# A change to a kernel

A Trainium2 kernel in raw Bass. Each change is traced through the code before it is run; then its result is given, and at the end why.

## The inputs

From the reference program:

~~~python
D_MODEL = 1024
BATCH = 1
SEQ = 1024
DEPTH = 1
DEC_BATCH = 8
DEC_SEQ = 8
PAST_LEN = 8192
PAGE_SIZE = 128
D_CONV = D_MODEL
CONV_W = 3
GLA_HEADS = 4
GLA_DK = D_MODEL // 2
GLA_DV = D_MODEL
DK_HEAD = GLA_DK // GLA_HEADS
DV_HEAD = GLA_DV // GLA_HEADS
GATE_RANK = 16
GATE_NORMALIZER = 16.0
GLA_CHUNK = 64
D_IN = 3 * D_CONV + 2 * GLA_DK + 2 * GLA_DV + GATE_RANK + 2 * D_MODEL
N_EXPERTS = 64
TOP_K = 8
N_GROUPS = 8
TOPK_GROUPS = 4
D_EXPERT = D_MODEL // 4
D_SHARED = D_MODEL // 4
ROUTED_SCALE = 2.5
MOE_BLOCK = 128
EPS = 1e-6
kernel_name = "hybrid_conv_gla_moe_adaln_step"
_drawn_inputs = setup_inputs
def setup_inputs(seed: int = 0) -> dict:
    key = jax.random.key(seed)
    ks = jax.random.split(key, 32)
    def nrm(k, shape, s):
        return jax.random.normal(k, shape, jnp.float32) * s
    D = D_MODEL
    return {
        "x_prompt": nrm(ks[0], (BATCH, SEQ, D), 1.0),
        "x_sample": nrm(ks[1], (DEC_BATCH, DEC_SEQ, D), 1.0),
        "state_conv": nrm(ks[2], (DEPTH, DEC_BATCH, CONV_W - 1, D_CONV), 1.0),
        "state_gla": nrm(ks[3], (DEPTH, DEC_BATCH, GLA_HEADS, DK_HEAD, DV_HEAD), 0.5),
        "c_prompt": nrm(ks[4], (BATCH, D), 1.0),
        "c_sample": nrm(ks[5], (DEC_BATCH, D), 1.0),
        "w_ada": nrm(ks[6], (DEPTH, D, 6 * D), 0.5 * D ** -0.5),
        "b_ada": nrm(ks[7], (DEPTH, 6 * D), 0.02),
        "norm1_w": 1.0 + nrm(ks[8], (DEPTH, D), 0.02),
        "w_in": nrm(ks[9], (DEPTH, D, D_IN), D ** -0.5),
        "conv_w": nrm(ks[10], (DEPTH, CONV_W, D_CONV), CONV_W ** -0.5),
        "w_gk": nrm(ks[11], (DEPTH, GATE_RANK, GLA_DK), GATE_RANK ** -0.5),
        "b_gk": nrm(ks[12], (DEPTH, GLA_DK), 0.02),
        "gla_norm_w": 1.0 + nrm(ks[13], (DEPTH, DV_HEAD), 0.02),
        "w_out_conv": nrm(ks[14], (DEPTH, D_CONV, D), D_CONV ** -0.5),
        "w_out_gla": nrm(ks[15], (DEPTH, GLA_DV, D), GLA_DV ** -0.5),
        "w_o": nrm(ks[16], (DEPTH, D, D), D ** -0.5),
        "norm2_w": 1.0 + nrm(ks[17], (DEPTH, D), 0.02),
        "router_w": nrm(ks[18], (DEPTH, D, N_EXPERTS), D ** -0.5),
        "router_bias": nrm(ks[19], (DEPTH, N_EXPERTS), 0.01),
        "we_gate": nrm(ks[20], (DEPTH, N_EXPERTS, D, D_EXPERT), D ** -0.5),
        "we_up": nrm(ks[21], (DEPTH, N_EXPERTS, D, D_EXPERT), D ** -0.5),
        "we_down": nrm(ks[22], (DEPTH, N_EXPERTS, D_EXPERT, D), D_EXPERT ** -0.5),
        "ws_gate": nrm(ks[23], (DEPTH, D, D_SHARED), D ** -0.5),
        "ws_up": nrm(ks[24], (DEPTH, D, D_SHARED), D ** -0.5),
        "ws_down": nrm(ks[25], (DEPTH, D_SHARED, D), D_SHARED ** -0.5),
        "final_norm_w": 1.0 + nrm(ks[26], (D,), 0.02),
    }
def setup_inputs(seed=0):
    import zlib
    import numpy as np
    out = dict(_drawn_inputs(seed))
    spreads = {}
    factors = {'b_gk': 6.33, 'gla_norm_w': 5.314, 'final_norm_w': 2.775}
    for name, (base, spread) in spreads.items():
        noise = np.random.default_rng([zlib.crc32(name.encode()), seed]).standard_normal(out[name].shape)
        drawn = base * np.exp(spread * noise) if base else spread * noise
        out[name] = __import__('jax').numpy.asarray(drawn.astype(out[name].dtype))
    for name, factor in factors.items():
        out[name] = (out[name] * factor).astype(out[name].dtype)
    return out
~~~

## The kernel

This version passes the check below. Parts that the changes do not touch are left out, as marked.

~~~python
from contextlib import ExitStack
import numpy as np
import concourse.bass as bass
from concourse import mybir
# ... lines 5 to 10 stand in the diff
P = 128
D = 1024
KD = D // P
TP = 1024
NB, LS = 8, 8
TS = NB * LS
T = TP + TS
NT = TP // P
HEADS, DK, DV = 4, 128, 256
CH = 64
RANK = 16
E, GROUPS, TOPG, TOPK = 64, 8, 4, 8
EG = E // GROUPS
FE = 256
SCALE_R = 2.5
EPS = 1e-6
B_ = 128
NBLK = (T * TOPK + E * (B_ - 1) + B_ - 1) // B_
NSLOT = NBLK * B_
PIECES = [(0, 384), (384, 384), (768, 320)]
C_B, C_C, C_H, C_Q, C_K, C_V, C_G, C_Z = 0, D, 2 * D, 3 * D, 3 * D + 512, 4 * D, 5 * D, 6 * D
C_UA, C_UB = 6 * D + RANK, 7 * D + RANK
SW = 384
V_ADA, V_N1, V_N2, V_CONV, V_BGK, V_GNW, V_END = 0, 48, 56, 64, 88, 92, 94
SH1, SC1, G1, SH2, SC2, G2 = range(6)
BIG = 1e30
CW = 3
def tok(t):
# ... lines 39 to 41 left out
        self.sem, self.base, self.n, self.outer = sem, 0, 0, None
# ... lines 43 to 53 left out
class Chain(Tally):
    def __init__(self, eng, sem):
        super().__init__(sem)
        self.eng = eng
    def step(self, ins):
        self.mark(ins)
        self.eng.wait_ge(self.sem, self.value())
# ... lines 61 to 75 left out
def build(nc, a, o):
    ctx = ExitStack()
    with ctx:
        early = []
        def sem(name):
            early.append(nc.alloc_semaphore(name))
            return early[-1]
        def maker(stack):
            return lambda name, shape, dt=F32: stack.enter_context(nc.sbuf_tensor(name, shape, dt))
        sb = maker(ctx)
        acc = [ctx.enter_context(nc.psum_tensor(f"acc{i}", [P, 3, 512], F32)) for i in range(2)]
        side = [ctx.enter_context(nc.psum_tensor(f"side{i}", [P, 512], F32)) for i in range(2)]
        xT_d = nc.dram_tensor("xT_d", [KD, P, T], F32, kind="Internal").ap()
        h2_d = nc.dram_tensor("h2_d", [T, D], F32, kind="Internal").ap()
        base_d = nc.dram_tensor("base_d", [T, D], F32, kind="Internal").ap()
        tok_d = nc.dram_tensor("tok_d", [NSLOT, 1], F32, kind="Internal").ap()
        g2_d = nc.dram_tensor("g2_d", [2, P, D], F32, kind="Internal").ap()
        y_d = nc.dram_tensor("y_d", [NSLOT, D], F32, kind="Internal").ap()
        ident = sb("ident", [P, P])
        ones = sb("ones", [P, P])
        eps = sb("eps", [P, 1])
        vec = sb("vec", [P, V_END])
        mod = sb("mod", [P, 6 * KD, NB + 1])
        amp = sb("amp", [P, 2, KD, NB + 1])
# ... lines 100 to 106 stand in the diff
        g.ident, g.ones, g.eps, g.vec, g.mod, g.amp = ident, ones, eps, vec, mod, amp
        with ExitStack() as mix:
            sm = maker(mix)
            g.hT = sm("hT", [P, KD, T])
            g.ogT = sm("ogT", [P, KD, T])
            g.stT = sm("stT", [P, KD, 16])
# ... lines 113 to 124 left out
class Norm:
    def __init__(self, g, tag, which, src, dst, sq, rst):
        self.g, self.which, self.src, self.dst, self.sq, self.rst = g, which, src, dst, sq, rst
# ... lines 128 to 136 left out
    def act(self, eng, src_ready):
        g = self.g
        for k in range(KD):
            eng.wait_ge(*src_ready(k))
            if k >= 2:
                eng.wait_ge(self.sq_used, k - 1)
            g.nc.scalar.activation(self.sq[k % 2][:, 0:T], self.src[:, k, :], ACT.Square).then_inc(self.sq_ready, 1)
        eng.wait_ge(self.sq_used, KD)
        for d, s in zip(flat2(self.rst[:, 0:T]), slot2(g.acc[1])):
            g.nc.scalar.activation(d, s, ACT.Sqrt, scale=1.0 / D, bias=g.eps[:]).then_inc(self.root, 1)
    def act_prompt(self, eng):
        g = self.g
        for k in range(KD):
            eng.wait_ge(self.scaled, k + 1)
# ... lines 151 to 153 left out
    def pe(self, eng):
        g = self.g
        for k in range(KD):
            eng.wait_ge(self.sq_ready, k + 1)
# ... lines 158 to 161 left out
    def dve(self, eng):
        g = self.g
        eng.wait_ge(self.root, 2)
        g.nc.vector.reciprocal(self.rst[:, 0:T], self.rst[:, 0:T]).then_inc(self.inv, 1)
        eng.wait_ge(self.inv, 1)
# ... lines 167 to 169 left out
    def dve_sample(self, eng):
        g = self.g
        v = self.dst[:, :, TP:T].rearrange("p k (b t) -> p k b t", b=NB)
        eng.wait_ge(self.scaled, KD)
# ... lines 174 to 176 left out
        eng.wait_ge(self.sample1, 1)
        g.nc.vector.tensor_tensor(v, v, sh, ALU.add).then_inc(self.sample2, 1)
    def wait_done(self, eng):
        eng.wait_ge(self.prompt, KD)
        eng.wait_ge(self.sample2, 1)
def stage1(g):
    nc, a, sem = g.nc, g.a, g.sem
    NSLAB = 6 * D // SW
    JS = SW // P
    with ExitStack() as st:
        sb = g.maker(st)
# ... lines 188 to 199 left out
        x_in = [sem(f"x_in{i}") for i in range(2)]
# ... lines 201 to 215 left out
        def _(pool):
            pool.memset(g.ident[:], 0.0).then_inc(const0, 1)
# ... lines 218 to 223 left out
        def _(sp):
# ... lines 225 to 230 left out
            for _, lo, hi, src in rows:
                sp.dma_start(vrow[lo:hi, :], src).then_inc(rows_in, 16)
# ... lines 233 to 235 left out
            with sp.Fori(0, NT // 2) as i:
                for u in range(2):
                    sp.wait_ge(x_turned, i * 2)
                    sp.dma_start(xin[u][:], xp[0, bass.ds(i * (2 * P) + u * P, P), :]).then_inc(x_in[u], 16)
            sp.wait_ge(x_turned, NT - 1)
            sp.dma_start(xin[0][0:TS, :], xs.rearrange("b t d -> (b t) d")).then_inc(x_in[0], 16)
            w = a["w_ada"][0].rearrange("(k p) f -> p k f", p=P)
            with sp.Fori(0, NSLAB // 2) as i:
                for u in range(2):
                    sp.wait_ge(ada_used[u], i)
                    sp.dma_start(g.slab[u][:], w[:, :, bass.ds(i * (2 * SW) + u * SW, SW)]).then_inc(ada_in[u], 16)
# ... lines 247 to 250 left out
        def _(pe):
# ... lines 252 to 259 left out
            def turn(u, n):
                out = g.acc[u][:, 0:2, :].rearrange("p a (b c) -> p (a b) c", b=4)
                for k in range(KD):
                    mm = nc.tensor.transpose(out[:, k, 0:n], xin[u][0:n, k * P:(k + 1) * P], g.ident[0:n, 0:n])
                mm.then_inc(x_turned, 1)
            with pe.Fori(0, NT // 2) as i:
                for u in range(2):
                    pe.wait_ge(x_in[u], i * 16 + 16)
                    pe.wait_ge(x_copied, i * 2)
                    turn(u, P)
            pe.wait_ge(x_in[0], 16 * (NT // 2 + 1))
# ... lines 271 to 285 left out
        def _(act):
            act.wait_ge(rowsT, 1)
            nc.scalar.activation(csig[:], g.side[0][:, 128:200], ACT.Sigmoid).then_inc(csig_ready, 1)
# ... lines 289 to 292 left out
        def _(dve):
# ... lines 294 to 299 left out
            def copy(u, at, n):
                src = g.acc[u][:, 0:2, :].rearrange("p a (b c) -> p (a b) c", b=4)
                nc.vector.tensor_copy(xT[:, :, at], src[:, :, 0:n]).then_inc(x_copied, 1)
# ... lines 303 to 313 left out
            nc.vector.tensor_tensor(g.mod[:], g.side[1][:, 0:6 * KD * (NB + 1)].rearrange("p (j b) -> p j b", b=NB + 1),
                                    g.vec[:, V_ADA:V_N1].unsqueeze(2).to_broadcast([P, 6 * KD, NB + 1]),
                                    ALU.add).then_inc(mod_ready, 1)
            dve.wait_ge(mod_ready, 1)
            for w, (seg, v) in enumerate(((SC1, V_N1), (SC2, V_N2))):
                nc.vector.scalar_tensor_tensor(out=g.amp[:, w], in0=g.mod[:, seg * KD:(seg + 1) * KD, :], scalar=1.0,
                                               in1=g.vec[:, v:v + KD].unsqueeze(2).to_broadcast([P, KD, NB + 1]),
                                               op0=ALU.add, op1=ALU.mult).then_inc(amp_ready, 1)
# ... lines 322 to 336 left out
def stage2(g):
    nc, a, sem, o = g.nc, g.a, g.sem, g.o
# ... lines 339 to 342 left out
    with ExitStack() as st:
        sb = g.maker(st)
# ... lines 345 to 354 left out
        km = sb("km", [TS, NB, DK])
        v = sb("v", [P, NT + 1, DV])
        S = sb("S", [P, 2, DV])
        s0 = sb("s0", [P, NB, DV])
        scm = sb("scm", [P, P])
        rmask = sb("rmask", [P, T])
        maskp = sb("maskp", [P, P])
        masks = sb("masks", [TS, TS])
        seqm = sb("seqm", [TS, NB])
        consts0 = sem("c2_0")
        consts = sem("c2")
        z_in = sem("z_in")
        zT_ready = sem("zT_ready")
        slab_in = [sem(f"slab_in{i}") for i in range(2)]
        wgk_in, s0_in = sem("wgk_in"), sem("s0_in")
        prod = sem("prod")
        free = [sem(f"free{i}") for i in range(2)]
        side_done = sem("side_done")
# ... lines 373 to 391 left out
        def _(pool):
# ... lines 393 to 399 left out
            for k, (m, w, n) in enumerate(((maskp, CH, P), (masks, LS, TS))):
                v3 = m[:].rearrange("p (b t) -> p b t", t=w)
                pool.affine_select(out=v3, in_=v3, compare_op=ALU.is_ge, fill=0.0, base=0,
                                   pattern=[[w, n // w], [1, w]], channel_multiplier=-1).then_inc(consts0, 1)
                pool.wait_ge(consts0, 5 + k)
                pool.affine_select(out=v3, in_=v3, compare_op=ALU.is_ge, fill=0.0, base=0,
                                   pattern=[[-w, n // w], [0, w]], channel_multiplier=1).then_inc(consts, 1)
            pool.affine_select(out=seqm[:], in_=seqm[:], compare_op=ALU.is_ge, fill=0.0, base=0,
                               pattern=[[-LS, NB]], channel_multiplier=1).then_inc(consts0, 1)
            pool.wait_ge(consts0, 7)
            pool.affine_select(out=seqm[:], in_=seqm[:], compare_op=ALU.is_ge, fill=0.0, base=LS - 1,
                               pattern=[[LS, NB]], channel_multiplier=-1).then_inc(consts, 1)
            with pool.Fori(0, HEADS) as h:
                pool.wait_ge(gla_v, h * NSTEP + NSTEP)
                pool.dma_start(o["gla_p"][0, 0, bass.ds(h, 1)].rearrange("h p v -> p (h v)"), S[:, 0, :]).then_inc(s_out, 16)
                pool.dma_start(o["gla_s"][0, :, bass.ds(h, 1)].rearrange("b h p v -> p (b h) v"), s0[:]).then_inc(s_out, 16)
            pool.wait_ge(s_out, 32 * HEADS)
        @blk.sync
        def _(sp):
            sp.dma_start(wz[:], w_in[:, :, C_Z:C_Z + RANK]).then_inc(z_in, 16)
            with sp.Fori(0, HEADS) as h:
                def slab(s, cols):
                    at = 0
                    for c, n in cols:
                        sp.dma_start(g.slab[s % 2][:, :, at:at + n], w_in[:, :, bass.ds(c, n)]).then_inc(slab_in[s % 2], 16)
                        at += n
                sp.wait_ge(prod, h * NBL)
                sp.dma_start(wgk[:], a["w_gk"][0][:, bass.ds(h * DK, DK)]).then_inc(wgk_in, 16)
# ... lines 428 to 431 left out
                sp.dma_start(s0[:], a["state_gla"][0, :, bass.ds(h, 1)].rearrange("b h p v -> p (b h) v")).then_inc(s0_in, 16)
# ... lines 433 to 544 left out
        def _(act):
            ch = Chain(act, ach)
            with act.Fori(0, HEADS) as h:
# ... lines 548 to 570 left out
                for kind, x, y in events:
# ... lines 572 to 577 left out
                    if kind == "gla" and (y[0] == "second" or y == ("sample", 0)):
# ... lines 579 to 581 left out
                        src = g.side[1][:, 0:2 * P].rearrange("p (e c) -> p e c", e=2)[:, :, 0:n]
# ... lines 583 to 593 left out
        def _(dve):
# ... lines 595 to 601 left out
            with dve.Fori(0, HEADS) as h:
# ... lines 603 to 636 left out
                for r in range(5):
                    dve.wait_ge(side_done, h * 8 + r + 1)
                    src = g.side[r % 2][:].rearrange("p (u v) -> p u v", u=2)
# ... lines 640 to 644 left out
                for r in range(3):
                    dve.wait_ge(side_done, h * 8 + 6 + r)
                    src = g.side[(r + 1) % 2][:].rearrange("p (u v) -> p u v", u=4)
# ... lines 648 to 724 left out
def stage3(g):
    nc, a, sem, o = g.nc, g.a, g.sem, g.o
# ... lines 727 to 732 left out
    with ExitStack() as st:
        sb = g.maker(st)
# ... lines 735 to 750 left out
        def _(sp):
# ... lines 752 to 756 left out
            with sp.Fori(0, 2) as i:
                for u in range(2):
                    sp.wait_ge(prod, i * PER + (PROD1 - 2 + 2 * u))
                    sp.dma_start(g.slab[u][:, :, 0:2 * P], w_o[:, :, bass.ds(i * (4 * P) + u * 2 * P, 2 * P)]).then_inc(slab_in[u], 16)
                    for r in range(2):
                        sp.wait_ge(x1_done[r], i * 2 + u)
                        sp.dma_start(xb[r][:], g.xT_d[bass.ds(i * 4 + (2 * u + r), 1)].rearrange("k p t -> p (k t)")).then_inc(xb_in[r], 16)
# ... lines 764 to 811 left out
        def _(dve):
# ... lines 813 to 815 left out
            with dve.Fori(0, KD) as j:
# ... lines 817 to 823 left out
                V.tensor_tensor(merged[:, bass.ds(j, 1), :].rearrange("p k t -> p (k t)"), t1[:], t2[:], ALU.add).then_inc(merged_done, 1)
            with dve.Fori(0, 2) as i:
                for u in range(2):
                    for r in range(2):
# ... lines 828 to 841 left out
                        V.tensor_tensor(d3[2], xs[:, r, :].rearrange("p (b t) -> p b t", b=NB), x3[2], ALU.add).then_inc(x1_done[r], 1)
# ... lines 843 to 846 left out
def stage4(g):
    nc, a, sem = g.nc, g.a, g.sem
    x1T, h2T = g.hT, g.ogT
    with ExitStack() as st:
        sb = g.maker(st)
# ... lines 852 to 863 left out
        bnum = sb("bnum", [P, 2])
# ... lines 865 to 870 left out
        eq = sb("eq", [P, GROUPS, GROUPS])
        gr = sb("gr", [P, GROUPS])
        gmk = sb("gmk", [P, GROUPS])
        goff = sb("goff", [P, GROUPS])
        cm = sb("cm", [P, E])
        v8 = sb("v8", [P, 8])
        mr = sb("mr", [P, E])
        wsum = sb("wsum", [P, 1])
        wrec = sb("wrec", [P, 1])
        sel = sb("sel", [P, NT + 1, E])
        wn = sb("wn", [P, NT + 1, E])
        od = sb("od", [P, NT + 1, E])
        cnt_i = sb("cnt_i", [P, E], I32)
        nb_i = sb("nb_i", [P, E], I32)
        nb = sb("nb", [P, E])
        pend = sb("pend", [P, E])
        pst = sb("pst", [P, E])
# ... lines 888 to 894 stand in the diff
        gx_ready = sem("gx_ready")
        g2_mm, g2_done, g2_out = sem("g2_mm"), sem("g2_done"), sem("g2_out")
        sh_mm = sem("sh_mm")
        sh_sig, sh_v = sem("sh_sig"), sem("sh_v")
        x_mm, y_mm, h_mm, l_mm = sem("x_mm"), sem("y_mm"), sem("h_mm"), sem("l_mm")
# ... lines 900 to 906 left out
        be_done, be_mm, row_done = sem("be_done"), sem("be_mm"), sem("row_done")
# ... lines 908 to 912 left out
        def _(sp):
            sp.dma_start(g.slab[0][:, :, 0:FE], a["ws_gate"][0].rearrange("(k p) f -> p k f", p=P)).then_inc(w_in, 16)
            sp.dma_start(g.slab[1][:, :, 0:FE], a["ws_up"][0].rearrange("(k p) f -> p k f", p=P)).then_inc(w_in, 16)
            sp.dma_start(wsd[:], a["ws_down"][0].rearrange("(k p) f -> p k f", p=P)).then_inc(w_in, 16)
            sp.dma_start(rw[:], a["router_w"][0].rearrange("(k p) f -> p k f", p=P)).then_inc(w_in, 16)
            sp.dma_start(rb[:], a["router_bias"].to_broadcast([P, E])).then_inc(w_in, 16)
            sp.wait_ge(g2_done, 2)
            sp.dma_start(g.g2_d.rearrange("w p d -> p w d"), g2[:]).then_inc(g2_out, 16)
            for t in range(NTT):
                s, n = tok(t)
                sp.wait_ge(ht_done, 2 * t + 2)
                sp.dma_start(g.h2_d[s:s + n, :], ht[t % 2][0:n, :]).then_inc(ht_out[t % 2], 16)
                sp.wait_ge(bt_add, t + 1)
                sp.dma_start(g.base_d[s:s + n, :], bt[t % 2][0:n, :]).then_inc(bt_out[t % 2], 16)
            sp.wait_ge(tok_out, 16 * NTT * TOPK)
            table = g.tok_d.rearrange("(b s) o -> b (s o)", s=B_)
            sp.dma_start(trow[0][:], table[0:P, :]).then_inc(tok_in, 16)
            sp.dma_start(trow[1][0:NBLK - P, :], table[P:NBLK, :]).then_inc(tok_in, 16)
# ... lines 931 to 935 left out
        def _(pool):
# ... lines 937 to 945 left out
            pool.iota(bnum[:], pattern=[[P, 2]], base=0, channel_multiplier=1, allow_small_or_imprecise_dtypes=True).then_inc(c1, 1)
# ... lines 947 to 950 left out
            for t in range(NTT):
                n = tok(t)[1]
                for k in range(TOPK):
                    pool.indirect_dma_start(out=g.tok_d, out_offset=bass.IndirectOffsetOnAxis(ap=g.dest8[0:n, t, k:k + 1], axis=0),
                                            in_=tokid[0:n, t:t + 1], in_offset=None).then_inc(tok_out, 16)
            pool.wait_ge(tok_out, 16 * NTT * TOPK)
        @blk.tensor
        def _(pe):
            M = nc.tensor.matmul
# ... lines 960 to 977 left out
            for t in range(NTT):
# ... lines 979 to 983 left out
                mm.then_inc(x_mm, 1)
# ... lines 985 to 989 left out
                mm.then_inc(y_mm, 1)
                for i in range(2):
# ... lines 992 to 995 left out
                    mm.then_inc(h_mm, 1)
                pe.wait_ge(sc_ready, t)
                for k in range(KD):
                    mm = M(g.acc[1][0:n, 2, 0:E], h2T[:, k, s:s + n], rw[:, k, :], start=(k == 0), stop=(k == KD - 1))
# ... lines 1000 to 1003 left out
            for t in range(NTT):
                out = g.acc[0][:, t // NT, (t % NT) * E:(t % NT + 1) * E]
                M(out, below[:], sel[:, t, :], start=True, stop=(t == 0))
                for q in range(t):
                    M(out, g.ones[:], sel[:, q, :], start=False, stop=(q == t - 1))
            for t in range(NTT):
# ... lines 1010 to 1017 stand in the diff
            nc.tensor.transpose(g.side[0][:, P:NBLK], trow[1][0:NBLK - P, :], g.ident[0:NBLK - P, 0:NBLK - P]).then_inc(tok_mm, 1)
        @blk.scalar
        def _(act):
            for e in range(2):
                act.wait_ge(sh_mm, 2 * e + 1)
                if e == 1:
                    act.wait_ge(sh_v, 2)
                for d, s in zip(flat2(t1[:]), slot2(g.acc[0])):
                    x = nc.scalar.activation(d, s, ACT.Sigmoid)
                x.then_inc(sh_sig, 1)
            for t in range(NTT):
                s, n = tok(t)
                for i in range(2):
                    act.wait_ge(h_mm, 2 * t + 1 + i)
                    if t >= 2 and i == 0:
                        act.wait_ge(ht_out[t % 2], 16 * (t // 2))
                    nc.scalar.activation(ht[t % 2][0:n, i * 512:(i + 1) * 512], g.side[i][0:n, :], ACT.Copy).then_inc(ht_done, 1)
# ... lines 1035 to 1037 left out
                nc.scalar.activation(sc[0:n, :], g.acc[1][0:n, 2, 0:E], ACT.Sigmoid).then_inc(sc_ready, 1)
        @blk.vector
        def _(dve):
            V = nc.vector
            ch = Chain(dve, dch)
            V.tensor_copy(gx[:, :, 0:P], g.mod[:, G2 * KD:, 0:1].to_broadcast([P, KD, P])).then_inc(gx_ready, 1)
            V.tensor_copy(gx[:, :, P:].rearrange("p k (b t) -> p k b t", b=NB),
                          g.mod[:, G2 * KD:, 1:NB + 1].unsqueeze(3).to_broadcast([P, KD, NB, LS])).then_inc(gx_ready, 1)
# ... lines 1046 to 1064 left out
            for t in range(NTT):
# ... lines 1066 to 1070 left out
                dve.wait_ge(y_mm, t + 1)
                V.tensor_tensor(b, g.acc[1][0:n, 0:2, :].rearrange("p a c -> p (a c)"), g2[0:n, w, :], ALU.mult).then_inc(bt_mul, 1)
                dve.wait_ge(bt_mul, t + 1)
                dve.wait_ge(x_mm, t + 1)
                V.tensor_tensor(b, g.acc[0][0:n, 0:2, :].rearrange("p a c -> p (a c)"), b, ALU.add).then_inc(bt_add, 1)
# ... lines 1076 to 1106 left out
            ch.step(V.tensor_scalar(cnt_i[:], g.acc[0][:, 2, 0:E], float(B_ - 1), None, ALU.add))
            ch.step(V.tensor_scalar(nb_i[:], cnt_i[:], 7, None, ALU.arith_shift_right))
            ch.step(V.tensor_copy(nb[:], nb_i[:]))
            ch.step(V.tensor_tensor_scan(pend[:], g.ones[:, 0:E], nb[:], 0.0, ALU.mult, ALU.add))
            ch.step(V.tensor_tensor(pst[:], pend[:], nb[:], ALU.subtract))
            ch.step(V.tensor_scalar(pst[:], pst[:], float(B_), None, ALU.mult))
            V.tensor_tensor(dest[:, 0:NT, :], g.acc[0][:, 0, :].rearrange("p (t e) -> p t e", t=NT),
                            pst[:].unsqueeze(1).to_broadcast([P, NT, E]), ALU.add)
            ch.step(V.tensor_tensor(dest[:, NT, :], g.acc[0][:, 1, 0:E], pst[:], ALU.add))
            for k in range(TOPK):
                for what, out in ((dest, d8f), (wn, g.w8)):
                    ch.step(V.scalar_tensor_tensor(out=pick[:], in0=od[:], scalar=float(k + 1), in1=what[:],
# ... lines 1119 to 1276 stand in the diff
def stage6(g):
    nc, a, sem, o = g.nc, g.a, g.sem, g.o
    NTT = NT + 1
    with ExitStack() as st:
        sb = g.maker(st)
        R = 6
        yg = [sb(f"yg{i}", [P, D]) for i in range(R)]
        base = [sb(f"base{i}", [P, D]) for i in range(2)]
        g2 = sb("g2b", [P, 2, D])
        fw = sb("fw", [P, D])
        acc = [sb(f"ysum{i}", [P, D]) for i in range(2)]
        sqs = sb("sqs", [P, D])
# ... lines 1289 to 1295 left out
        add = sem("add6")
# ... lines 1297 to 1302 left out
        def _(pool):
            n_ = 0
            for t in range(NTT):
                n = tok(t)[1]
                for k in range(TOPK):
                    if n_ >= R:
                        pool.wait_ge(add, n_ - R + 1)
                    pool.indirect_dma_start(out=yg[n_ % R][0:n, :], out_offset=None, in_=g.y_d,
                                            in_offset=bass.IndirectOffsetOnAxis(ap=g.dest8[0:n, t, k:k + 1], axis=0)
                                            ).then_inc(y_in[n_ % R], 16)
                    n_ += 1
        def store(sp, t):
            s, n = tok(t)
            sp.wait_ge(yo_ready, t + 1)
            dst = o["y_p"][0, s:s + n, :] if t < NT else o["y_s"].rearrange("b t d -> (b t) d")
            sp.dma_start(dst, yo[t % 2][0:n, :]).then_inc(out_done[t % 2], 16)
        @blk.sync
        def _(sp):
            sp.dma_start(fw[:], a["final_norm_w"].rearrange("(o d) -> o d", o=1).to_broadcast([P, D])).then_inc(c_in, 16)
# ... lines 1322 to 1333 left out
        def _(act):
            for t in range(NTT):
# ... lines 1336 to 1341 left out
                nc.scalar.activation(rt[0:n, t:t + 1], ss[0:n, t:t + 1], ACT.Sqrt, scale=1.0 / D, bias=g.eps[0:n]).then_inc(root_ready, 1)
        @blk.vector
        def _(dve):
# ... lines 1345 to 1356 left out
            for t in range(NTT):
                n = tok(t)[1]
                s = acc[t % 2][0:n, :]
                for k in range(TOPK):
                    dve.wait_ge(y_in[n_ % R], 16 * (n_ // R + 1))
                    row, w = yg[n_ % R][0:n, :], g.w8[0:n, t, k:k + 1]
# ... lines 1363 to 1366 left out
                    else:
                        dve.wait_ge(add, n_)
                        x = V.scalar_tensor_tensor(out=s, in0=row, scalar=w, in1=s, op0=ALU.mult, op1=ALU.add)
                    x.then_inc(add, 1)
                    n_ += 1
                dve.wait_ge(add, n_)
# ... lines 1373 to 1375 left out
                V.tensor_tensor(s, s, base[t % 2][0:n, :], ALU.add).then_inc(x2_ready, 1)
# ... lines 1377 to 1394 left out
~~~

## The check

Each version is built for the chip and then run in the instruction-level simulator with its race detector on. The run must end, and the outputs must be finite and agree with the reference within bounds. A version can fail by a data race, a semaphore race, a deadlock, NaN or inf, wrong values, a read of memory that it has not written, or a refusal by the build. The simulator fills memory that was never written with NaN and refuses most reads of bytes that still belong to an earlier tile.

## Change 1, to the kernel above

~~~diff
--- before.py
+++ after.py
@@ -5,6 +5,7 @@
 ALU = mybir.AluOpType
 ACT = mybir.ActivationFunctionType
 F32 = mybir.dt.float32
+F32R = mybir.dt.float32r
 I32 = mybir.dt.int32
 U32 = mybir.dt.uint32
 AX = mybir.AxisListType.X
@@ -100,7 +101,7 @@
         g = Shared()
         g.dest8 = sb("dest8", [P, NT + 1, TOPK], U32)
         g.w8 = sb("w8", [P, NT + 1, TOPK])
-        g.row = sb("row", [1, 2 * P], I32)
+        g.row = sb("row", [1, 6 * P + 1], I32)
         g.idx = sb("idx", [P, NBLK], U32)
         g.nc, g.a, g.o, g.sem, g.maker, g.acc, g.side = nc, a, o, sem, maker, acc, side
         g.xT_d, g.h2_d, g.base_d, g.tok_d, g.y_d, g.g2_d = xT_d, h2_d, base_d, tok_d, y_d, g2_d
@@ -888,7 +889,10 @@
         dest = sb("dest", [P, NT + 1, E])
         pick = sb("pick", [P, NT + 1, E])
         d8f = sb("d8f", [P, NT + 1, TOPK])
-        be = sb("be", [P, 2])
+        be = sb("be", [P, 6])
+        used = sb("used", [P, E])
+        gi = sb("gi", [P, 2], I32)
+        gp = sb("gp", [P, 2])
         trow = [sb(f"trow{i}", [P, P]) for i in range(2)]
         c0, c1, c2 = sem("c4_0"), sem("c4_1"), sem("c4_2")
         w_in = sem("ws_in")
@@ -1010,8 +1014,8 @@
                 mm = M(g.acc[0][:, 2, 0:E], g.ones[:], sel[:, t, :], start=(t == 0), stop=(t == NTT - 1))
             mm.then_inc(rank_mm, 1)
             pe.wait_ge(be_done, 2)
-            for c in range(2):
-                mm = M(g.acc[1][0:1, 0, c * P:(c + 1) * P], be[:, c:c + 1], g.ident[:], start=True, stop=True)
+            for c in range(6):
+                mm = M(g.acc[1][0:1, c // 3, c % 3 * P:(c % 3 + 1) * P], be[:, c:c + 1], g.ident[:], start=True, stop=True)
             mm.then_inc(be_mm, 1)
             pe.wait_ge(tok_in, 32)
             nc.tensor.transpose(g.side[0][:, 0:P], trow[0][:], g.ident[:])
@@ -1119,158 +1123,259 @@
                                                    op0=ALU.is_equal, op1=ALU.mult))
                     ch.step(V.tensor_reduce(out[:, :, k], pick[:], AX, ALU.add))
             V.tensor_copy(g.dest8[:], d8f[:]).then_inc(dest_done, 2)
+            ch.step(V.tensor_scalar(used[:], nb[:], 0.5, None, ALU.is_ge))
+            ch.step(V.tensor_tensor(pst[:], pend[:], nb[:], ALU.subtract))
             for c in range(2):
-                ch.step(V.tensor_scalar(cm[:], pend[:], bnum[:, c:c + 1], None, ALU.is_le))
+                b = bnum[:, c:c + 1]
+                ch.step(V.tensor_scalar(cm[:], pend[:], b, None, ALU.is_le))
                 ch.step(V.tensor_reduce(be[:, c:c + 1], cm[:], AX, ALU.add))
-                V.tensor_scalar(be[:, c:c + 1], be[:, c:c + 1], float(E - 1), None, ALU.min).then_inc(be_done, 1)
+                ch.step(V.tensor_scalar(be[:, c:c + 1], be[:, c:c + 1], float(E - 1), None, ALU.min))
+                ch.step(V.scalar_tensor_tensor(out=cm[:], in0=pst[:], scalar=b, in1=used[:], op0=ALU.is_le, op1=ALU.mult))
+                ch.step(V.tensor_reduce(be[:, 2 + c:3 + c], cm[:], AX, ALU.add))
+                ch.step(V.tensor_scalar(be[:, 2 + c:3 + c], be[:, 2 + c:3 + c], -1.0, None, ALU.add))
+                ch.step(V.scalar_tensor_tensor(out=cm[:], in0=pst[:], scalar=b, in1=used[:], op0=ALU.is_equal, op1=ALU.mult))
+                ch.step(V.tensor_reduce(be[:, 4 + c:5 + c], cm[:], AX, ALU.add))
+            ch.step(V.tensor_copy(gi[:], be[:, 2:4]))
+            ch.step(V.tensor_scalar(gi[:], gi[:], 1, None, ALU.bitwise_and))
+            ch.step(V.tensor_copy(gp[:], gi[:]))
+            V.scalar_tensor_tensor(out=be[:, 4:6], in0=gp[:], scalar=1.0, in1=be[:, 4:6], op0=ALU.add, op1=ALU.mult).then_inc(be_done, 2)
+            ch.step(V.tensor_scalar(cnt_i[0:1, 0:1], pend[0:1, E - 1:E], 1.0, None, ALU.add))
+            ch.step(V.tensor_scalar(g.row[0:1, 6 * P:6 * P + 1], cnt_i[0:1, 0:1], 1, None, ALU.arith_shift_right))
             dve.wait_ge(be_mm, 1)
-            ch.step(V.tensor_copy(g.row[0:1, 0:2 * P], g.acc[1][0:1, 0, 0:2 * P]))
-            V.tensor_copy(g.row[0:1, 2 * P - 1:2 * P], pend[0:1, E - 1:E]).then_inc(row_done, 1)
+            V.tensor_copy(g.row[0:1, 0:6 * P].rearrange("p (a c) -> p a c", a=2), g.acc[1][0:1, 0:2, 0:3 * P]).then_inc(row_done, 1)
             dve.wait_ge(tok_mm, 1)
             V.tensor_copy(g.idx[:], g.side[0][:, 0:NBLK]).then_inc(idx_done, 1)
 def stage5(g):
     nc, a, sem = g.nc, g.a, g.sem
     with ExitStack() as st:
         sb = g.maker(st)
-        wgu = [sb(f"wgu{i}", [P, KD, 2 * FE]) for i in range(2)]
-        wd = [sb(f"wd{i}", [P, 2, D]) for i in range(2)]
+        raw = [sb(f"raw{i}", [P, KD, 2 * FE]) for i in range(2)]
+        rawd = [sb(f"rawd{i}", [P, 2, D]) for i in range(2)]
+        wgu = [sb(f"wgu{x}", [P, 2, KD, 2 * FE], F32R) for x in "hl"]
+        wd = [sb(f"wd{x}", [P, 2, 2, D], F32R) for x in "hl"]
         xg = [sb(f"xg{i}", [P, D]) for i in range(2)]
-        xe = [sb(f"xe{i}", [P, KD, B_]) for i in range(2)]
+        xe = [[sb(f"xe{i}{x}", [P, KD, B_], F32R) for x in "hl"] for i in range(2)]
         sg = [sb(f"sg{i}", [P, FE]) for i in range(2)]
         hh = [sb(f"hh{i}", [P, FE]) for i in range(2)]
-        hT = [sb(f"hTe{i}", [P, 2, B_]) for i in range(2)]
+        hT = [[sb(f"hTe{i}{x}", [P, 2, B_], F32R) for x in "hl"] for i in range(2)]
         ys = [sb(f"ys{i}", [P, D]) for i in range(2)]
         def pair(name):
             return [sem(f"{name}{i}") for i in range(2)]
-        gu_in, wd_in = pair("gu_in"), pair("wd_in")
+        raw_in = pair("raw_in")
+        hi_done = sem("hi_done")
+        lo_done = sem("lo_done")
+        LO0 = 4
         x_in = pair("xg_in")
-        x_mm, xe_ready = pair("xe_mm"), pair("xe_ready")
+        x_mm, xhi, xlo = pair("xe_mm"), pair("xhi"), pair("xlo")
         gu_mm = pair("gu_mm")
         sg_ready, hm, h_ready = pair("sg_ready"), pair("hm"), pair("h_ready")
-        h_mm, hT_ready = pair("h_mm"), pair("hT_ready")
+        h_mm, hhi, hlo = pair("h_mm"), pair("hhi"), pair("hlo")
         y_mm, ys_ready, y_out = pair("ye_mm"), pair("ys_ready"), pair("y_out")
         blk = st.enter_context(nc.Block())
         xps = g.acc[0][:, 0:2, :]
         gps = [g.side[0], g.side[1]]
         hps = g.acc[0][:, 2, :]
         yps = g.acc[1][:, 0:2, :]
+        NPAIR = NBLK // 2
+        LEAST = -(-T * TOPK // (2 * B_))
+        def table(eng, which, b, most):
+            return eng.value_load(g.row[0:1, bass.ds(b + which * 2 * P, 1)], min_val=0, max_val=most)
+        def pairs_in_use(eng):
+            return eng.value_load(g.row[0:1, 6 * P:6 * P + 1], min_val=LEAST, max_val=NPAIR)
         @blk.sync
         def _(sp):
-            with sp.Fori(0, NBLK // 2) as i:
-                for u in range(2):
-                    e = sp.value_load(g.row[0:1, bass.ds(i * 2 + u, 1)], min_val=0, max_val=E - 1)
-                    sp.wait_ge(gu_mm[u], i)
-                    for w, name in enumerate(("we_gate", "we_up")):
-                        sp.dma_start(wgu[u][:, :, w * FE:(w + 1) * FE],
-                                     a[name][0][bass.ds(e, 1)].rearrange("e (k p) f -> p (e k) f", p=P)).then_inc(gu_in[u], 16)
-                    sp.wait_ge(y_mm[u], i)
-                    sp.dma_start(wd[u][:], a["we_down"][0][bass.ds(e, 1)].rearrange("e (k p) f -> p (e k) f", p=P)).then_inc(wd_in[u], 16)
+            with sp.Fori(0, NBLK) as b:
+                flag = table(sp, 2, b, 2)
+                for p in range(2):
+                    with sp.If(flag.eq(p + 1)):
+                        e = table(sp, 0, b, E - 1)
+                        gr = table(sp, 1, b, E - 1)
+                        sp.wait_ge(lo_done, gr * 3 + (LO0 - 3))
+                        for w, name in enumerate(("we_gate", "we_up")):
+                            sp.dma_start(raw[p][:, :, w * FE:(w + 1) * FE],
+                                         a[name][0][bass.ds(e, 1)].rearrange("e (k p) f -> p (e k) f", p=P)).then_inc(raw_in[p], 16)
+                        sp.dma_start(rawd[p][:], a["we_down"][0][bass.ds(e, 1)].rearrange("e (k p) f -> p (e k) f", p=P)).then_inc(raw_in[p], 16)
         @blk.gpsimd
         def _(pool):
-            for b in range(NBLK):
-                u, c = b % 2, b // 2
-                if c > 0:
-                    pool.wait_ge(x_mm[u], c)
-                pool.indirect_dma_start(out=xg[u][:], out_offset=None, in_=g.h2_d,
-                                        in_offset=bass.IndirectOffsetOnAxis(ap=g.idx[:, b:b + 1], axis=0)).then_inc(x_in[u], 16)
+            used = pairs_in_use(pool)
+            def gather(c):
+                for u in range(2):
+                    pool.wait_ge(x_mm[u], c + 1)
+                    b = 2 * c + u
+                    pool.indirect_dma_start(out=xg[u][:], out_offset=None, in_=g.h2_d,
+                                            in_offset=bass.IndirectOffsetOnAxis(ap=g.idx[:, b:b + 1], axis=0)).then_inc(x_in[u], 16)
+            for c in range(NPAIR):
+                if c < LEAST:
+                    gather(c)
+                else:
+                    with pool.If(used > c):
+                        gather(c)
+            for u in range(2):
+                pool.wait_ge(y_out[u], used * 16 + 16)
         @blk.tensor
         def _(pe):
             M = nc.tensor.matmul
             def turn(u, c, cp):
                 pe.wait_ge(x_in[u], c * 16 + 16)
-                pe.wait_ge(xe_ready[1 - u], cp)
+                pe.wait_ge(xlo[1 - u], cp + 1)
                 out = xps.rearrange("p a (b c) -> p (a b) c", b=4)
                 for k in range(KD):
                     mm = nc.tensor.transpose(out[:, k, :], xg[u][:, k * P:(k + 1) * P], g.ident[:])
                 mm.then_inc(x_mm[u], 1)
-            def down(u, c, cp):
-                pe.wait_ge(h_ready[u], c + 1)
-                pe.wait_ge(hT_ready[1 - u], cp)
+            def three(out, x, w, first, last):
+                M(out, x[1], w[0], start=first, stop=False)
+                M(out, x[0], w[1], start=False, stop=False)
+                return M(out, x[0], w[0], start=False, stop=last)
+            def down(u, c, cp, gr):
+                pe.wait_ge(h_ready[u], c + 2)
+                pe.wait_ge(hlo[1 - u], cp + 1)
                 for f in range(2):
                     mm = nc.tensor.transpose(hps[:, f * P:(f + 1) * P], hh[u][:, f * P:(f + 1) * P], g.ident[:])
                 mm.then_inc(h_mm[u], 1)
-                pe.wait_ge(hT_ready[u], c + 1)
-                pe.wait_ge(wd_in[u], c * 16 + 16)
-                pe.wait_ge(ys_ready[1 - u], cp)
+                pe.wait_ge(hlo[u], c + 2)
+                pe.wait_ge(lo_done, gr * 3 + (LO0 + 3))
+                pe.wait_ge(ys_ready[1 - u], cp + 1)
                 for hf in range(2):
                     for f in range(2):
-                        mm = M(yps[:, hf, :], hT[u][:, f, :], wd[u][:, f, hf * 512:(hf + 1) * 512], start=(f == 0), stop=(f == 1))
+                        ws = [w[:, bass.ds(gr % 2, 1), f, hf * 512:(hf + 1) * 512].rearrange("p g n -> p (g n)") for w in wd]
+                        mm = three(yps[:, hf, :], [x[:, f, :] for x in hT[u]], ws, f == 0, f == 1)
                 mm.then_inc(y_mm[u], 1)
-            def gate_up(u, c):
-                pe.wait_ge(xe_ready[u], c + 1)
-                pe.wait_ge(gu_in[u], c * 32 + 32)
-                pe.wait_ge(h_ready[u], c)
+            def gate_up(u, c, gr):
+                pe.wait_ge(xlo[u], c + 2)
+                pe.wait_ge(lo_done, gr * 3 + (LO0 + 2))
+                pe.wait_ge(h_ready[u], c + 1)
                 for k in range(KD):
-                    mm = M(gps[u][:], xe[u][:, k, :], wgu[u][:, k, :], start=(k == 0), stop=(k == KD - 1))
+                    ws = [w[:, bass.ds(gr % 2, 1), k, :].rearrange("p g n -> p (g n)") for w in wgu]
+                    mm = three(gps[u][:], [x[:, k, :] for x in xe[u]], ws, k == 0, k == KD - 1)
                 mm.then_inc(gu_mm[u], 1)
+            def group(b):
+                return table(pe, 1, b, E - 1)
+            used = pairs_in_use(pe)
             turn(0, 0, 0)
-            gate_up(0, 0)
-            with pe.Fori(0, NBLK // 2 - 1) as i:
-                turn(1, i, i + 1)
-                down(0, i, i)
-                gate_up(1, i)
-                turn(0, i + 1, i + 1)
-                down(1, i, i + 1)
-                gate_up(0, i + 1)
-            L = NBLK // 2 - 1
+            gate_up(0, 0, group(0))
+            with pe.Fori(0, NPAIR - 1) as i:
+                with pe.If(used > i + 1):
+                    gr = [group(i * 2 + d) for d in range(3)]
+                    turn(1, i, i + 1)
+                    down(0, i, i, gr[0])
+                    gate_up(1, i, gr[1])
+                    turn(0, i + 1, i + 1)
+                    down(1, i, i + 1, gr[1])
+                    gate_up(0, i + 1, gr[2])
+            L = used - 1
+            gr = [group(L * 2 + d) for d in range(2)]
             turn(1, L, L + 1)
-            down(0, L, L)
-            gate_up(1, L)
-            down(1, L, L + 1)
+            down(0, L, L, gr[0])
+            gate_up(1, L, gr[1])
+            down(1, L, L + 1, gr[1])
+        def split(eng, b, part):
+            flag = table(eng, 2, b, 2)
+            gr = table(eng, 1, b, E - 1)
+            for p in range(2):
+                with eng.If(flag.eq(p + 1)):
+                    part(p, gr)
+        H = KD // 2
         @blk.scalar
         def _(act):
-            def copy_x(u, c):
-                act.wait_ge(x_mm[u], c + 1)
-                act.wait_ge(gu_mm[u], c)
-                nc.scalar.activation(xe[u][:].rearrange("p k s -> p (k s)").rearrange("p (a c) -> p a c", a=2), xps,
-                                     ACT.Copy).then_inc(xe_ready[u], 1)
+            A = nc.scalar.activation
+            for u in range(2):
+                act.sem_inc(xhi[u], 1)
+                act.sem_inc(ys_ready[u], 1)
+                act.sem_inc(y_out[u], 16)
+            def split_gu(p, gr):
+                act.wait_ge(raw_in[p], (gr >> 1) * 48 + 48)
+                for q in range(2):
+                    A(wgu[0][:, p, q * H:(q + 1) * H, :], raw[p][:, q * H:(q + 1) * H, :], ACT.Copy).then_inc(hi_done, 1)
+            def split_d(p, gr):
+                A(wd[0][:, p], rawd[p][:], ACT.Copy).then_inc(hi_done, 1)
+            def split_x(u, c):
+                act.wait_ge(x_mm[u], c + 2)
+                act.wait_ge(gu_mm[u], c + 1)
+                A(xe[u][0][:].rearrange("p k s -> p (k s)").rearrange("p (a c) -> p a c", a=2), xps, ACT.Copy).then_inc(xhi[u], 1)
             def sigmoid(u, c):
-                act.wait_ge(gu_mm[u], c + 1)
-                act.wait_ge(h_ready[u], c)
-                nc.scalar.activation(sg[u][:], gps[u][:, 0:FE], ACT.Sigmoid).then_inc(sg_ready[u], 1)
-            def store(u, c, b):
-                act.wait_ge(ys_ready[u], c + 1)
-                act.dma_start(g.y_d[bass.ds(b * B_, B_), :] if not isinstance(b, int) else g.y_d[b * B_:(b + 1) * B_, :],
-                              ys[u][:]).then_inc(y_out[u], 16)
-            copy_x(0, 0)
+                act.wait_ge(gu_mm[u], c + 2)
+                act.wait_ge(h_ready[u], c + 1)
+                A(sg[u][:], gps[u][:, 0:FE], ACT.Sigmoid).then_inc(sg_ready[u], 1)
+            def finish(u, c, b):
+                act.wait_ge(h_mm[u], c + 2)
+                act.wait_ge(y_mm[u], c + 1)
+                A(hT[u][0][:], hps[:, 0:2 * B_].rearrange("p (f s) -> p f s", f=2), ACT.Copy).then_inc(hhi[u], 1)
+                act.wait_ge(y_mm[u], c + 2)
+                act.wait_ge(y_out[u], c * 16 + 16)
+                A(ys[u][:].rearrange("p (a c) -> p a c", a=2), yps, ACT.Copy).then_inc(ys_ready[u], 1)
+                act.wait_ge(ys_ready[u], c + 2)
+                act.dma_start(g.y_d[bass.ds(b * B_, B_), :], ys[u][:]).then_inc(y_out[u], 16)
+            used = pairs_in_use(act)
+            for b in range(2):
+                split(act, b, split_gu)
+                split(act, b, split_d)
+            split_x(0, 0)
             sigmoid(0, 0)
-            with act.Fori(0, NBLK // 2 - 1) as i:
-                copy_x(1, i)
-                sigmoid(1, i)
-                store(0, i, i * 2)
-                copy_x(0, i + 1)
-                sigmoid(0, i + 1)
-                store(1, i, i * 2 + 1)
-            L = NBLK // 2 - 1
-            copy_x(1, L)
+            with act.Fori(0, NPAIR - 1) as i:
+                with act.If(used > i + 1):
+                    for u in range(2):
+                        split_x(1 - u, i + u)
+                        finish(u, i, i * 2 + u)
+                        split(act, i * 2 + (u + 2), split_gu)
+                        sigmoid(1 - u, i + u)
+                        split(act, i * 2 + (u + 2), split_d)
+            L = used - 1
+            split_x(1, L)
+            finish(0, L, L * 2)
             sigmoid(1, L)
-            store(0, L, 2 * L)
-            store(1, L, 2 * L + 1)
-            for u in range(2):
-                act.wait_ge(y_out[u], 16 * (L + 1))
+            finish(1, L, L * 2 + 1)
         @blk.vector
         def _(dve):
             V = nc.vector
+            for u in range(2):
+                dve.sem_inc(xlo[u], 1)
+                dve.sem_inc(hlo[u], 1)
+                dve.sem_inc(h_ready[u], 1)
+                dve.sem_inc(x_mm[u], 1)
+                dve.sem_inc(gu_mm[u], 1)
+                dve.sem_inc(h_mm[u], 1)
+                dve.sem_inc(y_mm[u], 1)
+            dve.sem_inc(lo_done, LO0)
+            def split_gu(p, gr):
+                for q in range(2):
+                    dve.wait_ge(hi_done, gr * 3 + (q + 1))
+                    V.tensor_tensor(wgu[1][:, p, q * H:(q + 1) * H, :], raw[p][:, q * H:(q + 1) * H, :],
+                                    wgu[0][:, p, q * H:(q + 1) * H, :].bitcast(F32), ALU.subtract).then_inc(lo_done, 1)
+            def split_d(p, gr):
+                dve.wait_ge(hi_done, gr * 3 + 3)
+                V.tensor_tensor(wd[1][:, p], rawd[p][:], wd[0][:, p].bitcast(F32), ALU.subtract).then_inc(lo_done, 1)
+            def split_x(u, c):
+                dve.wait_ge(xhi[u], c + 2)
+                V.tensor_tensor(xe[u][1][:].rearrange("p k s -> p (k s)").rearrange("p (a c) -> p a c", a=2), xps,
+                                xe[u][0][:].bitcast(F32).rearrange("p k s -> p (k s)").rearrange("p (a c) -> p a c", a=2),
+                                ALU.subtract).then_inc(xlo[u], 1)
             def finish(u, c):
-                dve.wait_ge(h_mm[u], c + 1)
-                dve.wait_ge(y_mm[u], c)
-                V.tensor_copy(hT[u][:], hps[:, 0:2 * B_].rearrange("p (f s) -> p f s", f=2)).then_inc(hT_ready[u], 1)
-                dve.wait_ge(y_mm[u], c + 1)
-                dve.wait_ge(y_out[u], c * 16)
-                V.tensor_copy(ys[u][:].rearrange("p (a c) -> p a c", a=2), yps).then_inc(ys_ready[u], 1)
+                dve.wait_ge(hhi[u], c + 1)
+                V.tensor_tensor(hT[u][1][:], hps[:, 0:2 * B_].rearrange("p (f s) -> p f s", f=2), hT[u][0][:].bitcast(F32),
+                                ALU.subtract).then_inc(hlo[u], 1)
             def swiglu(u, c):
                 dve.wait_ge(sg_ready[u], c + 1)
-                dve.wait_ge(h_mm[u], c)
+                dve.wait_ge(h_mm[u], c + 1)
                 V.tensor_tensor(sg[u][:], gps[u][:, 0:FE], sg[u][:], ALU.mult).then_inc(hm[u], 1)
                 dve.wait_ge(hm[u], c + 1)
                 V.tensor_tensor(hh[u][:], gps[u][:, FE:2 * FE], sg[u][:], ALU.mult).then_inc(h_ready[u], 1)
+            used = pairs_in_use(dve)
+            for b in range(2):
+                split(dve, b, split_gu)
+                split(dve, b, split_d)
+            split_x(0, 0)
             swiglu(0, 0)
-            with dve.Fori(0, NBLK // 2 - 1) as i:
-                finish(0, i)
-                swiglu(1, i)
-                finish(1, i)
-                swiglu(0, i + 1)
-            L = NBLK // 2 - 1
+            with dve.Fori(0, NPAIR - 1) as i:
+                with dve.If(used > i + 1):
+                    for u in range(2):
+                        split_x(1 - u, i + u)
+                        finish(u, i)
+                        dve.wait_ge(y_mm[u], i + 2)
+                        split(dve, i * 2 + (u + 2), split_gu)
+                        swiglu(1 - u, i + u)
+                        split(dve, i * 2 + (u + 2), split_d)
+            L = used - 1
+            split_x(1, L)
             finish(0, L)
             swiglu(1, L)
             finish(1, L)
~~~

### Trace

1. Hunks in order.
- `F32R` is named.
- `g.row` grows from 256 to 769 int32.
- Stage 4: `be` goes to six columns; `used`, `gi`, `gp` are new.
- PE writes six row vectors into `acc[1]` banks 0 and 1.
- DVE builds expert, group and flag tables, plus a pair count at `row[768]`.
- Stage 5: weights go through `raw`/`rawd`, are split into high and low F32R halves in two slots, loaded once per expert. Loops on PE, ACT, DVE and Pool skip their bodies beyond a run-time pair count. Several semaphores are pre-incremented by `sem_inc`.

2. Constants. 1088*8 = 8704; NBLK = (8704+8128+127)//128 = 132; NPAIR = 66; LEAST = ceil(8704/256) = 34. The real block count lies between 68 and 132, so `(pend+1)>>1` lies in 34..66, inside `min_val=LEAST, max_val=NPAIR`.

3. Row layout. Column c goes to bank c//3 at c%3*128, and the copy `"p (a c) -> p a c", a=2` puts it at c*128. `table` reads `b + which*2*P`: expert at 0, group at 256, flag at 512, largest index 643. Each matmul has `start=True, stop=True` on its own columns. A later start clears only bits in the bank, and nothing accumulates afterwards, so the data stays (the Trainium skill's PSUM page says bits, not data).

4. Table arithmetic. Is `pst` still scaled by 128? `ch.step(V.tensor_tensor(pst[:], pend[:], nb[:], ALU.subtract))` recomputes it in blocks after its old readers. Group = used experts with pst<=b, minus one. Flag = (pst==b and used) times (group parity + 1). Experts of 2, 0 and 1 blocks give pend 2,2,3 and pst 0,2,2. Block 0 gives group 0, flag 1; block 1 group 0, flag 0; block 2 group 1, flag 2, expert 2. Past the last block the flag is 0. Right.

5. Ordering in stage 4. Every writer of `be` is a `ch.step` except the last, which carries `.then_inc(be_done, 2)`; PE waits for 2. `row[768]` is stepped before the op that raises `row_done`, and its bytes are disjoint from 0..767. `cnt_i` was consumed earlier by a stepped op. The scalar operands are [P,1] or immediates, and integer ops have I32 inputs and outputs.

6. Space in stage 5, per partition: raw 32768, rawd 16384, wgu 65536, wd 32768, xg 8192, xe 16384, sg+hh 4096, hT 4096, ys 8192; sum 188416. Outer tensors shown: ident 512, ones 512, eps 4, vec 376, mod 1728, amp 576, dest8 288, w8 288, row 3076, idx 528; sum 7888. Total 196304 against about 212992. Whether `mix` has closed before stage 5 stands in omitted lines, as does the `g.slab` allocation; the surviving tables being placed outside `mix` is consistent with that.

7. SP loads. `sp.wait_ge(lo_done, gr * 3 + (LO0 - 3))`: gr 0 needs 1, gr 1 needs 4, both met by the initial 4. gr 2 needs 7, which is group 0's three low splits done, so `raw[0]` is free. Low splits follow high splits through `hi_done`, so ACT's reads are over too. `raw_in[p]` reaches (gr>>1)*48+48 only when all three DMAs have landed, since the next set is held by `lo_done`.

8. Could ACT overwrite a weight slot PE still reads? At (i,u) it splits block 2i+u+2. If that starts group gr, group gr-2 ends at or before block 2i+u. `finish(u, i, ...)` has already waited `y_mm[u]` >= i+2, the end of block 2i+u including its gate matmuls. For i=0,u=0 that is block 0. DVE has `dve.wait_ge(y_mm[u], i + 2)`. Prologue blocks 0 and 1 use fresh slots. No overlap.

9. PE's weight waits: gate needs 3gr+6, that is 4+3gr+2; down needs 3gr+7. DVE emits groups in order, two gate pieces then one down piece, so counts identify pieces.

10. Deadlock, first trip.
- ACT and DVE split blocks 0 and 1. Pool passes `x_mm`>=1, PE turns block 0, `split_x(0,0)` brings xlo[0] to 2, gate_up(0,0) runs, then swiglu.
- PE turn(1,0) needs xlo[0]>=2. down(0,0) needs hlo[1]>=1 and ys_ready[1]>=1, both initial.
- ACT finish(0,0) writes hT high, DVE writes low, and PE multiplies, making y_mm[0]=2. ACT copies ys, then splits block 2 gate weights while PE runs gate_up(1,0), whose weights were split in the prologue.
- PE gate_up(0,1) needs block 2's gate weights, split before `sigmoid(1,0)`; down(0,1) needs its down weights, split just after. No cycle.

11. Middle trip i=20: down(1,20,21) needs hlo[0]>=22, raised by finish(0,20), and h_ready[1]>=22 from swiglu(1,20). Both precede it on DVE without needing it. Last: loop trip used-2 splits blocks 2L and 2L+1, and the epilogue splits none. Trips beyond are skipped by the same `used > i + 1` on all three engines, and Pool's `used > c` gathers exactly `used` pairs. Final `y_out` is 16+16*used, as Pool waits.

12. Semaphore races from mixed incrementers. x_mm: PE's increment follows x_in, which follows Pool's wait on DVE's increment. gu_mm[u]: PE needs xlo[u]>=2 from DVE after its own initial increments. h_mm needs h_ready>=2, y_mm needs hlo>=2, both from DVE. xhi and ys_ready are ACT only; lo_done, xlo, hlo and h_ready DVE only.

13. `y_out` starts at 16 by ACT before its first DMA. The Trainium skill's DMA page asks for a semaphore at 0 at first DMA use. Counts remain multiples of 16, with one store in flight per slot, so no wait is met early; whether a checker objects is not shown.

14. PSUM banks. `xps`: ACT reads, then DVE after xhi, and PE's next turn waits for xlo. `hps`: ACT, DVE after hhi, PE after hlo. `yps`: only ACT reads, PE waits ys_ready. `gps`: DVE waits sg_ready, PE waits h_ready. No two engines meet.

15. Operands. Each DVE subtract has at most one PSUM input, and paired SBUF inputs start at partition 0. Both matmul operands are F32R and written as F32R; `bitcast(F32)` serves only reads. `three` drops low*low, which is tiny. Starts fall only on the first product of each bank. Dynamic weight slices collapse to [P,512].

16. Skipped y_d blocks are never written; stage 6 gathers only `dest8` rows, which lie in used blocks. An odd tail block is gathered as before and has the last group's weights present.

17. Weighing: no fault followed to failure. The riskiest access is ACT's rewrite of a weight slot, closed by `act.wait_ge(y_mm[u], c + 2)`. Remaining doubt lies in omitted allocation, pre-incremented `y_out`, and register expressions. A pass is forecast.

Verdict before the run: it passes the check (chance of passing: 76 in 100).

### Result

The version deadlocked.

~~~text
DeadlockException: Deadlock detected!
simulate(): machine quiescent with 5 timeline(s) still parked — deadlock:
  The program has branches, so an instruction said to be still to come may never run.
  Core 0: PE is stuck at I-4889 (EventSemaphore, just before kernel.py:1226): lo_done (Sem103) is 4 and must be >= 6. Everything found on this core that adds to it has run; DVE I-6095 (EventSemaphore, just before kernel.py:1184) is the last in program order.
  Core 0: SP is stuck at I-6536 (EventSemaphore, just before kernel.py:1426): barrier_Pool_Activation_PE_DVE_SP_release (Sem97) is 0 and must be >= 1. PL I-6539 (EventSemaphore, just before kernel.py:1415) would add 4, but comes 327 instructions after I-4205, where PL is stuck; 1 more instruction would add to it.
  Core 0: ACT is stuck at I-5798 (EventSemaphore, just before kernel.py:1298): gu_mm0 (Sem112) is 1 and must be >= 2. PE I-4979 (Matmult, kernel.py:1228) would add 1, but comes 40 instructions after I-4889, where PE is stuck; 1 more instruction would add to it.
  Core 0: DVE is stuck at I-6276 (EventSemaphore, just before kernel.py:1359): sg_ready0 (Sem114) is 0 and must be >= 1. ACT I-5799 (Activation, kernel.py:1298) would add 1, but comes 1 instruction after I-5798, where ACT is stuck; 1 more instruction would add to it.
  Core 0: PL is stuck at I-4205 (RegisterMove, just before kernel.py:1205): xe_mm1 (Sem107) is 1 and must be >= 2. PE I-5051 (Matmult, kernel.py:1223) would add 1, but comes 66 instructions after I-4889, where PE is stuck; 1 more instruction would add to it.
~~~

## Trying a fix

PE waits for `lo_done` >= 6, the first `gate_up` with group 0. It is 4: `dve.sem_inc(lo_done, LO0)` ran, and the message finds no later adder. DVE is already at `sg_ready0`, past both prologue splits, ACT is past them at `gu_mm0`, and SP is at the closing barrier. So every split and load guarded by `flag.eq(p + 1)` was left out. The six adders in DVE's loop are not even listed, although `xe_mm1` adders inside `used > i + 1` are. Recounted, the table gives block 0 flag 1, so the condition is likely at fault: `eq` likely compares expressions during the build instead of emitting a run-time test. A repair must supply a live test at both sites. `>` is seen to keep its bodies in the program, and `% 2` separates flag 1 from 0 and 2.

~~~diff
--- before.py
+++ after.py
@@ -1181,4 +1181,6 @@
         def table(eng, which, b, most):
             return eng.value_load(g.row[0:1, bass.ds(b + which * 2 * P, 1)], min_val=0, max_val=most)
+        def starts(flag, p):
+            return flag > 1 if p == 1 else flag % 2 > 0
         def pairs_in_use(eng):
             return eng.value_load(g.row[0:1, 6 * P:6 * P + 1], min_val=LEAST, max_val=NPAIR)
@@ -1188,5 +1190,5 @@
                 flag = table(sp, 2, b, 2)
                 for p in range(2):
-                    with sp.If(flag.eq(p + 1)):
+                    with sp.If(starts(flag, p)):
                         e = table(sp, 0, b, E - 1)
                         gr = table(sp, 1, b, E - 1)
@@ -1273,5 +1275,5 @@
             gr = table(eng, 1, b, E - 1)
             for p in range(2):
-                with eng.If(flag.eq(p + 1)):
+                with eng.If(starts(flag, p)):
                     part(p, gr)
         H = KD // 2
~~~

For flags 0, 1 and 2 the new tests select no slot, slot 0 and slot 1, so SP loads and ACT and DVE split each group once; group 0 then brings `lo_done` to 7, enough for both of PE's first waits. No count or space changes. The risks are that the flag value itself is wrong, that `%` inside a comparison is refused, or that the split bodies, never run before, hide a race. The recounted slot waits favour a pass. Chance of passing: 66 in 100.

The patched version passed the check.

The run confirms that both tests were the fault and that `>` and `% 2` give a live branch; it does not show what `eq` returns, and the patched version was not run on a chip. The patch cures the fault, adds no order and gives nothing up. Neither site was tested alone. "The six adders in DVE's loop" is false: the loop builds two `u`, each with four gate adders and two down adders, so twelve.

## Why change 1 failed

The deciding rule is that a run-time branch needs a condition the engine evaluates; a value settled while the kernel is built drops or keeps the body for good. It comes from the message and the repair, and rests on no page of the Trainium skill. That `.eq` compares expression objects stays likely.

Before the change these lines needed no such test: stage 5 loaded each block's weights without a branch, in loops of fixed length.

On a chip, not run, PE would wait the same way: by the code, no instruction is left to raise the semaphore.

The trace in hindsight. Step 10 went wrong: "ACT and DVE split blocks 0 and 1" takes the branch bodies as entered. Step 1 skipped the condition, step 4 proved only that the table would hold flag 1 for block 0, and step 7 counted waits inside a body that never ran. No step quoted `flag.eq(p + 1)` or asked what `.eq` returns.

The same diff writes its other tests as `used > c` and `used > i + 1`, operators on a `value_load` result. `.eq` is the one method call among them, which was reason to doubt it.

Steps 8, 9 and 11 rest on the same assumption, though their counts hold once the branches run. Step 13's doubt about `y_out` did not arise; the patched version keeps that increment.

To carry over. When a change puts loads and semaphore increments inside run-time branches, check that each condition is an expression evaluated on the engine, and compare its spelling with the other run-time tests before counting any increment in its body.
